# A change to a kernel

A Trainium2 kernel in Tile. Each change is traced through the code before it is run; then its result is given, and at the end why.

## The inputs

From the reference program:

~~~python
D_MODEL = 1024
BATCH = 1
SEQ = 2048
DEPTH = 1
DEC_BATCH = 8
DEC_SEQ = 8
PAST_LEN = 1024
PAGE_SIZE = 128
D_MIX = D_MODEL
HEAD_DIM = 64
ATT_WIDTH = D_MIX // 2
N_HEADS = ATT_WIDTH // HEAD_DIM
N_KV_HEADS = N_HEADS // 2
N_IDX_HEADS = 8
D_IDX = 64
TOPK_MAX = 256
GM_WIDTH = D_MIX - ATT_WIDTH
GM_GROUPS = 8
GM_GROUP_DIM = GM_WIDTH // GM_GROUPS
CHUNK = 128
Q_BLOCK = 128
PLE_DIM = 256
ROPE_THETA = 500000.0
ROPE_FRACTION = 4
EPS = 1e-6
SPLIT_SIZES = (N_HEADS * HEAD_DIM, N_KV_HEADS * HEAD_DIM, N_KV_HEADS * HEAD_DIM,
               N_IDX_HEADS * D_IDX, D_IDX, N_IDX_HEADS, ATT_WIDTH,
               GM_WIDTH, GM_WIDTH, GM_WIDTH)
D_IN = sum(SPLIT_SIZES)
kernel_name = "hybrid_dsa_gmlp_decoder_step"
_first_inputs = setup_inputs
_narrow_inputs = setup_inputs
~~~

The reference program's inputs, by name, type and shape:

~~~text
x_prompt: float32 [1, 2048, 1024]
x_sample: float32 [8, 8, 1024]
cache_k: float32 [1, 80, 128, 4, 64]
cache_v: float32 [1, 80, 128, 4, 64]
cache_idx_k: float32 [1, 80, 128, 64]
page_table: int32 [8, 8]
p_prompt: float32 [1, 1, 2048, 256]
p_sample: float32 [1, 8, 8, 256]
norm_in_g: float32 [1, 1024]
w_in: float32 [1, 1024, 3656]
q_norm_g: float32 [1, 64]
k_norm_g: float32 [1, 64]
ln_v_g: float32 [1, 512]
ln_v_b: float32 [1, 512]
w_s: float32 [1, 8, 128, 128]
b_s: float32 [1, 8, 128]
w_out: float32 [1, 1024, 1024]
ple_norm_g: float32 [1, 1024]
w_ple_gate: float32 [1, 1024, 1024]
w_ple_proj: float32 [1, 256, 1024]
~~~

## The kernel

This version passes the check below. Parts that the changes do not touch are left out, as marked.

~~~python
import math
from contextlib import ExitStack
import numpy as np
import concourse.bass as bass
import concourse.tile as tile
from concourse import mybir
F32 = mybir.dt.float32
F32R = mybir.dt.float32r
BF = mybir.dt.bfloat16
I32 = mybir.dt.int32
U8 = mybir.dt.uint8
AF = mybir.ActivationFunctionType
OP = mybir.AluOpType
AX = mybir.AxisListType.X
PSUM = bass.MemoryType.PSUM
DRAM = bass.MemoryType.DRAM
D = 1024
SEQ = 2048
NB = 16
SB = 16
# ... lines 21 to 23 left out
K = 256
# ... lines 25 to 40 left out
SPS = 0
SY = 8
X_POOL = 0
SPB = 2
EXP = 2048
POOL_EVERY = 1000
POOL_FROM = 8
# ... lines 48 to 96 left out
def bcast(ap, n, parts=128):
    return bass.AP(tensor=ap.tensor, offset=ap.offset, ap=[[0, parts], [1, n]])
class Builder:
# ... lines 100 to 106 left out
    def split(self, hi, lo, src):
        nc = self.nc
        nc.scalar.activation(hi, src, AF.Copy)
        nc.vector.tensor_tensor(lo, src, hi.bitcast(F32), OP.subtract)
    def rope(self, eng, x, rt, h, pool, parts=128):
# ... lines 112 to 120 left out
    def build(self):
        tc, nc = self.tc, self.nc
        with ExitStack() as es:
            self.const = es.enter_context(tc.tile_pool(name="const", bufs=1))
# ... lines 125 to 132 left out
    def setup(self):
# ... lines 134 to 136 left out
        self.ident, self.tri, self.up = mats[:, 0], mats[:, 1], mats[:, 2]
# ... lines 138 to 145 left out
        self.s_q = [d.tile([128, 512], F32, name=f"s_q{b}") for b in range(17)]
# ... lines 147 to 152 left out
    def page_rows(self):
        nc, I, const = self.nc, self.I, self.const
        pt = const.tile([128, 64], I32, name="pt")
        nc.sync.dma_start(pt, bcast(I["page_table"], 64))
        pos = const.tile([128, 1], F32, name="pos")
        nc.gpsimd.iota(pos, pattern=[[0, 1]], base=0, channel_multiplier=1, allow_small_or_imprecise_dtypes=True)
# ... lines 159 to 171 left out
    def phase_a(self, eb):
        tc, nc, I, O = self.tc, self.nc, self.I, self.O
        with ExitStack() as es:
            pool = lambda name, bufs, **kw: es.enter_context(tc.tile_pool(name=name, bufs=bufs, reuse_waits="tile", **kw))
            ei = ExitStack()
            right = lambda name, bufs: ei.enter_context(tc.tile_pool(name=name, bufs=bufs, reuse_waits="tile", side="right"))
# ... lines 178 to 185 left out
            hp = pool("a_h", 6)
            wp = pool("a_w", 2)
            rp = pool("a_raw", 3)
            xp = ei.enter_context(tc.tile_pool(name="a_x", bufs=2, reuse_waits="tile"))
# ... lines 190 to 206 left out
            ident = self.ident
# ... lines 208 to 220 left out
            def split_h(b):
                P = self.rows(b)
                h = x_tiles.pop(b)[:P]
                hh, hl = hT[b]
                for j in range(2):
                    ps = self.tp.tile([128, 4, 128], F32, name="tp")
                    for k in range(4):
                        kk = j * 4 + k
                        nc.tensor.transpose(ps[:, k, :P], h[:, kk * 128:(kk + 1) * 128], ident[:P, :P])
                    s = slice(j * 4, j * 4 + 4)
                    if b == SB:
                        self.split(hh[:, s, 0:64], hh[:, s, 64:128], ps[:, :, 0:64])
                    else:
                        self.split(hh[:, s], hl[:, s], ps)
            def load_w(ci, r):
# ... lines 236 to 239 left out
                for k in range(8):
                    raw = rp.tile([128, 328], F32, name="raw")
                    o = 0
                    for c0, cn in segs:
                        nc.sync.dma_start(raw[:, o:o + cn], I["w_in"][0, k * 128:(k + 1) * 128, c0:c0 + cn])
                        o += cn
                    if r == 0 and ci == 0 and k % 2:
                        nc.scalar.activation(wh[:, k, :n], raw[:, :n], AF.Copy)
                    else:
                        nc.gpsimd.tensor_scalar(wh[:, k, :n], raw[:, :n], 1.0, 1.0, op0=OP.mult, op1=OP.mult)
                    (nc.vector if k < WLO_DVE[r] else nc.gpsimd).tensor_tensor(wl[:, k, :n], raw[:, :n], wh[:, k, :n].bitcast(F32), OP.subtract)
                return wh, wl, n
            def load_out(j):
                wh = wp.tile([128, 8, 328], F32R, name="whi")
                wl = wp.tile([128, 8, 328], F32R, name="wlo")
                for i in range(8):
                    raw = rp.tile([128, 328], F32, name="raw")[:, :256]
                    k, c0 = 4 + i % 4, j * 512 + i // 4 * 256
                    nc.sync.dma_start(raw, I["w_out"][0, k * 128:(k + 1) * 128, c0:c0 + 256])
                    nc.gpsimd.tensor_scalar(wh[:, i, :256], raw, 1.0, 1.0, op0=OP.mult, op1=OP.mult)
                    nc.gpsimd.tensor_tensor(wl[:, i, :256], raw, wh[:, i, :256].bitcast(F32), OP.subtract)
                return wh, wl
            def proj(w, b):
# ... lines 263 to 265 left out
                if b == SB:
# ... lines 267 to 269 left out
                    za = wk.tile([128, 328], F32, name="vt")[:64, :n]
                    nc.scalar.activation(za, z[64:128], AF.Copy)
# ... lines 272 to 284 left out
            def spatial(blocks, g):
                main = [b for b in blocks if b != SB]
                t, n = vslot[main[0]][0], len(main)
                gs = slice(g * 64, g * 64 + 64)
                ps = self.tp.tile([128, 8, 64], F32, name="tp")
                nc.tensor.matmul(ps[:, :n], lhsT=self.wsT[:, g], rhs=t[:, :n, gs], start=True, stop=True)
                nc.scalar.activation(t[:, :n, gs], ps[:, :n], AF.Identity, bias=self.bsT[:, g:g + 1])
                if SB in blocks:
                    v = vn_of(SB)[:, gs]
                    ps = self.tp.tile([128, 8, 64], F32, name="tp")
                    nc.tensor.matmul(ps[:64, 0], lhsT=self.wsS[:, g], rhs=v, start=True, stop=True)
                    nc.scalar.activation(v, ps[:64, 0], AF.Identity, bias=self.bsS[:, g:g + 1])
            def post(name, b, z):
                P = self.rows(b)
                rt = ropet[:, b]
                if name == "x1":
# ... lines 301 to 303 left out
                    else:
                        nc.scalar.activation(self.absw[:P, b], w, AF.Abs, scale=(8 * 64) ** -0.5)
                        nc.scalar.activation(self.sgn[:P, b], w, AF.Sign)
                    kin2 = wk.tile([128, 2, 64], F32, name="kin")[:P]
                    nc.scalar.activation(kin2, z[:, None, 0:64].to_broadcast([P, 2, 64]), AF.Copy)
                    self.rope(nc.vector, kin2, rt, 2, wk, P)
# ... lines 310 to 312 left out
                    def ki_t():
                        ps = self.tp.tile([128, 4, 128], F32, name="tp")
                        nc.tensor.transpose(ps[:, 0, :P], kin2.rearrange("p a d -> p (a d)"), ident[:P, :P])
                        kst = self.ki[:, b, :P]
                        nc.scalar.activation(kst, ps[:, 0, :P], AF.Copy)
                        nc.vector.tensor_tensor(kst[64:128], ps[64:128, 0, :P], kst[64:128].bitcast(F32), OP.subtract)
                    later.append(ki_t)
                if name in ("x1", "x2"):
                    zq = z[:, 72:328] if name == "x1" else z
                    h0 = 0 if name == "x1" else 4
                    qn = wk.tile([128, 4, 64], F32, name="qn", bufs=3)[:P]
                    if b == SB:
                        nc.scalar.activation(qn, zq.rearrange("p (h d) -> p h d", h=4), AF.Copy)
                    else:
                        nc.vector.tensor_tensor(qn, zq.rearrange("p (h d) -> p h d", h=4),
                                                self.absw[:P, b, h0:h0 + 4, None].to_broadcast([P, 4, 64]), OP.mult)
                    self.rope(nc.gpsimd, qn, rt, 4, wk, P)
                    nc.sync.dma_start(self.s_qi[b][:P, h0 * 64:h0 * 64 + 256], qn)
                elif name in ("q0", "q1", "k"):
                    isq = name != "k"
                    zz = z.rearrange("p (h d) -> p h d", h=4)
                    sq = wk.tile([128, 4, 64], F32, name="sq", bufs=1)[:P]
                    st = self.tiny.tile([128, 12], F32, name="qst")[:P]
                    nc.scalar.activation(sq, zz, AF.Square)
                    nc.vector.tensor_reduce(st[:, 0:4], sq, axis=AX, op=OP.add)
                    nc.gpsimd.tensor_scalar(st[:, 4:8], st[:, 0:4], 1.0 / 64, EPS, op0=OP.mult, op1=OP.add)
                    nc.gpsimd.tensor_tensor(st[:, 8:12], st[:, 4:8], self.mhalf[:P], OP.pow)
                    qn = wk.tile([128, 4, 64], F32, name="qn", bufs=3)[:P]
                    nc.scalar.activation(qn, zz, AF.Copy)
                    def scaled():
                        (nc.gpsimd if Q_POOL[r] else nc.vector).tensor_tensor(qn, qn, qkg[:P, 0 if isq else 1, None, :].to_broadcast([P, 4, 64]), OP.mult)
                        nc.vector.tensor_tensor(qn, qn, st[:, 8:12, None].to_broadcast([P, 4, 64]), OP.mult)
                        self.rope(nc.vector, qn, rt, 4, wk, P)
                        if isq:
                            h0 = 0 if name == "q0" else 256
                            nc.sync.dma_start(self.s_q[b][:P, h0:h0 + 256], qn)
                        else:
                            dst = O["k_sample"].rearrange("o a t h d -> (o a t) h d") if b == SB else O["k_prompt"][0, 0, b * 128:(b + 1) * 128]
                            nc.sync.dma_start(dst, qn)
                    later.append(scaled)
                elif name == "v":
                    vt = wk.tile([128, 256], F32, name="vt")[:P]
                    nc.scalar.activation(vt, z, AF.Copy)
                    dst = O["v_sample"].rearrange("o a t h d -> (o a t) (h d)") if b == SB else O["v_prompt"][0, 0, b * 128:(b + 1) * 128].rearrange("t h d -> t (h d)")
                    nc.sync.dma_start(dst, vt)
                elif name in ("ga0", "ga1"):
                    vt = wk.tile([128, 256], F32, name="vt")[:P]
# ... lines 360 to 362 left out
                elif name in ("vm0", "vm1"):
# ... lines 364 to 366 left out
                    if name == "vm1":
                        st = self.tiny.tile([128, 12], F32, name="vst")[:P]
# ... lines 369 to 372 left out
                        def normed():
                            nc.vector.tensor_scalar(v, v, st[:, 6:7], st[:, 9:10], op0=OP.subtract, op1=OP.mult)
# ... lines 375 to 378 left out
                        later.append(normed)
                elif name in ("u0", "u1", "gm0", "gm1"):
                    gt = wk.tile([128, 256], F32, name="vt")[:P]
# ... lines 382 to 391 left out
            def pump(budget):
                credit[0] = min(credit[0], 0.0) + budget
                while credit[0] > 0 and (blocks_due or primed or dots or tops):
                    if not primed and blocks_due and not (dots and active[0] == SB):
                        b = blocks_due.pop(0)
                        primed.append((b, self.sample_idx() if b == SB else self.idx(b)))
                        next(primed[0][1])
                    if not dots and primed and len(tops) < 2:
                        active[0], g = primed.pop()
                        dots.append(g)
                    turn[0] ^= 1
                    l = (dots, tops)[turn[0]]
                    if l:
                        try:
                            v = next(l[0])
                            if isinstance(v, tuple):
                                tops.append(self.topk(*v))
                                v = 0
                            credit[0] -= v
                        except StopIteration:
                            l.pop(0)
# ... lines 413 to 434 left out
            iota = ac.tile([128, SEQ], mybir.dt.int16, name="iota")
            nc.gpsimd.iota(iota, pattern=[[1, SEQ]], base=0, channel_multiplier=0)
# ... lines 437 to 445 left out
            for si, (r, c) in enumerate(seq):
# ... lines 447 to 449 left out
                if name == "vm0":
                    t = vp.tile([128, 6, 512], F32, name="vn")
                    for j, b in enumerate(blocks):
# ... lines 453 to 487 left out
                ps = self.tp.tile([128, 4, 128], F32, name="tp")
# ... lines 489 to 512 left out
            order = list(range(NB)) + [SB]
# ... lines 514 to 534 left out
                            early = self.prep_early(eb, lambda: self.tp.tile([128, 4, 128], F32, name="tp"))
                        if u == FLAG_AT:
                            self.flag(self.tp.tile([128, 4, 128], F32, name="tp")[:, 0])
# ... lines 538 to 551 left out
            ps = self.tp.tile([128, 4, 128], F32, name="tp")
# ... lines 553 to 560 left out
            ps = self.tp.tile([128, 4, 128], F32, name="tp")
# ... lines 562 to 568 left out
        ps = self.tp.tile([128, 4, 128], F32, name="tp")
# ... lines 570 to 583 left out
    def idx(self, b):
        nc, wk, wk2 = self.nc, self.wk, self.wk2
        W = 128 * (b + 1)
        qds = self.load_qi(b)
        yield None
        qh, ql = [], []
        for j in range(2):
            qd = qds[j].rearrange("p h a d -> p h (a d)")
            ps = self.tp.tile([128, 4, 128], F32, name="tp")
            for h in range(4):
                nc.tensor.transpose(ps[:, h], qd[:, h], self.ident)
            qh.append(wk2.tile([128, 4, 128], F32R, name="qih", bufs=3))
            ql.append(wk2.tile([128, 4, 128], F32R, name="qil", bufs=3))
# ... lines 597 to 601 left out
        for c0 in range(0, W, 1024):
            cn = min(1024, W - c0)
            for h in range(8):
                ps = self.dp.tile([128, 1024], F32, name="dots")
                for s0 in range(0, cn, 512):
                    sn = min(512, cn - s0)
# ... lines 608 to 623 left out
    def sample_idx(self):
        nc, wk2, I = self.nc, self.wk2, self.I
        V = nc.vector
        qi = wk2.tile([128, 4, 128], F32R, name="qih", bufs=3).bitcast(F32)
        nc.gpsimd.memset(qi, 0.0)
        qv = qi.rearrange("p a (s h t) -> p a s h t", s=2, h=8)
        qds = self.load_qi(SB)
        yield None
        for j in range(2):
            qd = qds[j].rearrange("p h a d -> p h (a d)")
            ps = self.tp.tile([128, 4, 128], F32, name="tp")
            for h in range(4):
                nc.tensor.transpose(ps[:, h, :64], qd[:, h], self.ident[:64, :64])
            for s2 in range(2):
                hp = slice(s2 * 64, s2 * 64 + 64)
# ... lines 639 to 651 left out
        ps = self.tp.tile([128, 4, 128], F32, name="tp")
# ... lines 653 to 655 left out
        ps = self.tp.tile([128, 4, 128], F32, name="tp")
        kn = wk2.tile([128, 4, 2, 64], F32, name="qid", bufs=2).rearrange("p h a d -> p (h a d)")[:64, :128]
# ... lines 658 to 665 left out
        def fetch(i):
            if i < 8:
                raw = wk2.tile([128, 2, 4, 64], F32, name="sraw")
# ... lines 669 to 675 left out
            ds = self.tp.tile([128, 4, 128], F32, name="tp").rearrange("p a b -> p (a b)")[:, :n]
# ... lines 677 to 697 left out
                    ps = self.tp.tile([128, 4, 128], F32, name="tp")
# ... lines 699 to 713 left out
    def topk(self, b, acc, W, P, tri, diag):
        nc, wk2 = self.nc, self.wk2
        V = nc.vector
# ... lines 717 to 765 left out
        V.tensor_scalar(bel, mm, 0.5, None, op0=OP.is_ge)
# ... lines 767 to 774 left out
        yield W / 128
        V.tensor_tensor(z, z, junk, OP.add)
        v8 = self.tiny.tile([128, 16], F32, name="v8")[:P]
        V.max(v8[:, 0:8], z)
        V.scalar_tensor_tensor(v8[:, 8:16], self.io8[:P], j, v8[:, 0:8], op0=OP.is_equal, op1=OP.mult, accum_out=vj)
        V.tensor_scalar(v8[:, 8:16], self.io8[:P], j, 0.0, op0=OP.is_equal, op1=OP.add, accum_out=ck[:, 0:1])
        V.tensor_scalar(v8[:, 8:16], v8[:, 0:8], vj, 0.0, op0=OP.is_ge, op1=OP.add, accum_out=ck[:, 1:2])
        V.tensor_scalar(v8[:, 8:16], v8[:, 0:8], vj, 0.0, op0=OP.is_gt, op1=OP.add, accum_out=ck[:, 2:3])
# ... lines 783 to 786 left out
        mask = self.bp.tile([128, SEQ], BF, name="bfw")[:P, :W]
        V.tensor_scalar(mask, acc[:P], tf, BIG, op0=OP.is_lt, op1=OP.mult)
        nc.sync.dma_start(self.s_mask[b, :P, :W], mask)
        yield W / 128
    def flag(self, ps):
        nc, V, fp = self.nc, self.nc.vector, self.const
# ... lines 793 to 795 left out
        V.tensor_tensor(e[:, 0], n1, n2, OP.subtract)
        V.tensor_tensor(e[:, 0], e[:, 0], bel, OP.mult)
        V.tensor_tensor(e[:, 0], e[:, 0], n2, OP.add)
        V.tensor_tensor(e[:, 0], e[:, 0], j, OP.subtract)
        V.tensor_tensor(e[:, 0], e[:, 0], bel, OP.subtract)
# ... lines 801 to 805 left out
        sm = fp.tile([128, 2], F32, name="f_sm")
        V.tensor_reduce(sm[:, 0:1], e.rearrange("p a b -> p (a b)"), axis=AX, op=OP.add)
        V.memset(sm[:, 1:2], 1.0)
        nc.tensor.matmul(ps[:1, 0:1], lhsT=sm[:, 0:1], rhs=sm[:, 1:2], start=True, stop=True)
# ... lines 810 to 815 left out
    def exact_select(self, b0, b1):
        tc, nc = self.tc, self.nc
        V = nc.vector
        with ExitStack() as es:
            N = SEQ
            xp = es.enter_context(tc.tile_pool(name="x", bufs=1, reuse_waits="tile"))
# ... lines 822 to 839 left out
            def count(dst, src, thr, op):
                V.tensor_scalar(junk, src, thr, 0.0, op0=op, op1=OP.add, accum_out=dst)
            with tc.For_i(b0, b1, 1) as i:
# ... lines 843 to 849 left out
                for bit in range(30, -1, -1):
# ... lines 851 to 856 left out
                    V.tensor_tensor(a1, a1, a2, OP.subtract)
# ... lines 858 to 870 left out
                V.tensor_scalar(junk, score, xf, BIG, op0=OP.is_le, op1=OP.mult)
                V.scalar_tensor_tensor(junk, e, J, junk, op0=OP.is_ge, op1=OP.mult)
                nc.sync.dma_start(self.s_mask[bass.ds(i, 1), :, :N].rearrange("o p n -> (o p) n"), junk)
    def prep_early(self, eb, psum):
        tc, nc, I, O = self.tc, self.nc, self.I, self.O
        V = nc.vector
        ident = self.ident
        pool = lambda name, bufs: eb.enter_context(tc.tile_pool(name=name, bufs=bufs, reuse_waits="tile", side="right"))
        kv = pool("b_kv", 1)
        io = pool("b_io", 2)
        qp = pool("b_q", 2)
# ... lines 882 to 888 stand in the diff
        V.tensor_scalar(cm[:, 128:], self.tri, -1.0, None, op0=OP.mult)
        kvs, qs = {}, {}
        self.ms, self.prs = {}, {}
        def load_kv(i):
            rows = slice(i * 128, i * 128 + 128)
            k = raw.tile([128, 256], F32, name="b_kr")
            v = raw.tile([128, 256], F32, name="b_vr")
            nc.sync.dma_start(k, O["k_prompt"][0, 0, rows].rearrange("t h d -> t (h d)"))
# ... lines 897 to 906 stand in the diff
            W = 128 * (i + 1)
            if i >= 2:
                self.ms[i] = io.tile([128, SEQ], BF, name="b_mask")[:, :W]
# ... lines 910 to 940 stand in the diff
        load_kv(1)
        load_q(ORDER[0])
        for b in ORDER[:2]:
            if b < 2:
                load_mask(b)
# ... lines 946 to 956 stand in the diff
            yield
        er.close()
    def phase_b(self, eb):
        tc, nc, I, O = self.tc, self.nc, self.I, self.O
        V = nc.vector
        ident = self.ident
        self.fallback()
        for b in ORDER[:2]:
            if b >= 2:
                self.load_mask(b)
        with ExitStack() as es:
            pool = lambda name, bufs, **kw: es.enter_context(tc.tile_pool(name=name, bufs=bufs, reuse_waits="tile", **kw))
            sc = pool("s_c", 1)
# ... lines 970 to 1075 stand in the diff
                    nc.sync.dma_start(self.s_o[i], ga)
# ... lines 1077 to 1085 stand in the diff
                A, B = [], []
                if si < len(steps):
                    i, g = steps[si]
                    A = scores(i, g, prs[i])
                    at = si // 4
                    if g == 1 and at + 2 < NB:
                        self.load_mask(ORDER[at + 2])
                    due.append((si + (LAG_SMALL if i < 7 else LAG), steps[si]))
                while due and due[0][0] <= si:
                    B += values(*due.pop(0)[1])
                if not A and not B:
                    break
                pend = list(tail)
                tail.clear()
                na, nb = len(A), len(B)
                order = sorted([((k + 0.5) / na, 0, f) for k, f in enumerate(A)] +
                               [((k + 0.5) / nb, 1, f) for k, f in enumerate(B)], key=lambda t: t[:2])
                for n, (_, _, f) in enumerate(order):
                    f()
                    if n == min(1, len(order) - 1):
                        for args in pend:
                            out_part(*args)
                    if si >= FILL_AT:
                        fill_n += rate
                        while fill_n >= 1:
                            fill_n -= 1
                            next(fill, None)
                if si < len(steps) and g == 2 and at + 1 < NB:
                    self.prep_q(ORDER[at + 1], psum)
                    if at + 2 < NB:
                        self.load_q(ORDER[at + 2])
            for args in tail:
# ... lines 1118 to 1124 stand in the diff
        q = c.tile([64, 512], F32, name="s_qn")
        nc.sync.dma_start(q, self.s_q[SB][:64])
        kn = c.tile([128, 2, 256], F32, name="s_kpg", bufs=2)[:64, 0]
        nc.sync.dma_start(kn, O["k_sample"].rearrange("o a t h d -> (o a t) (h d)"))
        vn = c.tile([64, 256], F32, name="s_vn")
        nc.sync.dma_start(vn, O["v_sample"].rearrange("o a t h d -> (o a t) (h d)"))
        yield
        q2 = c.tile([64, 2, 2, 2, 64], F32, name="s_ga")
        for p in range(2):
            nc.gpsimd.tensor_copy(q2[:, p].rearrange("n r g d -> n g r d"),
                                  q[:, p * 256:p * 256 + 256].rearrange("n (g r d) -> n g r d", g=2, r=2))
        QS = c.tile([128, 8, 2, 2, 2, 8], F32, name="s_QS")
        nc.gpsimd.memset(QS, 0.0)
        yield
        ps = tp.tile([128, 2, 2, 128], F32, name="b_tp")
        for p in range(2):
            for r in range(2):
                nc.tensor.transpose(ps[:, p, r, :64], q2[:, p, r].rearrange("n g d -> n (g d)"), ident[:64, :64])
        for g in range(2):
            hp = slice(g * 64, g * 64 + 64)
            for p in range(2):
                for r in range(2):
                    V.tensor_copy(QS[hp, :, p, g, r, :], ps[hp, p, r, :64].rearrange("d (s t) -> d s t", s=8))
        yield
        knT = c.tile([128, 2, 64], F32, name="s_knT")
        ps = tp.tile([128, 2, 2, 128], F32, name="b_tp")
        for p in range(2):
            nc.tensor.transpose(ps[:, p, 0, :64], kn[:, p * 128:p * 128 + 128], ident[:64, :64])
        V.tensor_copy(knT, ps[:, :, 0, :64])
        ga = c.tile([64, 512], F32, name="s_ga")
        nc.sync.dma_start(ga, self.s_ga[SB][:64])
        ot = c.tile([128, 2, 2, 64], F32, name="s_ot")
        stt = c.tile([128, 4, 8], F32, name="s_st")
# ... lines 1158 to 1160 left out
        def fetch():
            if todo:
                s, ch = todo.pop(0)
                pg = c.tile([128, 2, 256], F32, name="s_kpg", bufs=2)
                self.pages(pg.rearrange("p k d -> p (k d)"), "cache_k", s, ch, 2)
                pgs.append(pg)
        fetch()
        for hf in range(2):
# ... lines 1169 to 1174 left out
            for ch in range(5):
                n = 256 if ch < 4 else 64
                kTs = {}
                for s4 in range(4):
                    s = hf * 4 + s4
                    if ch < 4:
                        pg = pgs.pop(0)
                        fetch()
                        for p in range(2):
                            ps = tp.tile([128, 2, 2, 128], F32, name="b_tp").rearrange("p a b n -> p (a b n)")
                            for k in range(2):
                                nc.tensor.transpose(ps[:, k * 128:k * 128 + 128], pg[:, k, p * 128:p * 128 + 128], ident)
                            kT = c.tile([128, 256], F32, name="s_kT", bufs=8)
                            nc.scalar.activation(kT.rearrange("d (x k) -> d x k", k=2), ps[:, :256].rearrange("d (k x) -> d x k", k=2), AF.Copy)
# ... lines 1189 to 1195 stand in the diff
                                         rhs=kT, start=True, stop=True, tile_position=(0, s4 * 32))
                    w = stt[:, hf * 2 + p]
                    V.tensor_tensor_reduce(out=SM[p][:, ch * 256:ch * 256 + n], in0=S,
                                           in1=m[:, ch * 256:ch * 256 + n], scale=1.0,
                                           scalar=3.0e38 if ch == 0 else w[:, ch - 1:ch], op0=OP.add, op1=OP.min,
                                           accum_out=w[:, ch:ch + 1])
                    yield
            for p in range(2):
                w = stt[:, hf * 2 + p]
                nc.scalar.activation(SM[p], SM[p], AF.Exp, bias=w[:, 4:5], scale=-1.0, accum_out=w[:, 5:6])
                V.reciprocal(w[:, 6:7], w[:, 5:6])
                nc.gpsimd.tensor_scalar(SM[p], SM[p], w[:, 6:7], 1.0, op0=OP.mult, op1=OP.mult)
            vts = {}
            def vpages(s4):
                for cc in range(2):
                    t = c.tile([128, 4, 256], F32, name="s_vpg", bufs=2)
# ... lines 1212 to 1218 left out
            for kb in range(9):
                kr = 128 if kb < 8 else 64
                ps = tp.tile([128, 2, 2, 128], F32, name="b_tp")
                for p in range(2):
                    if kb < 8:
                        src = SM[p][:, kb // 4 * 512:kb // 4 * 512 + 512].rearrange("r (x k) -> r k x", k=4)[:, kb % 4]
                    else:
                        src = SM[p][:, PAST:]
                    nc.tensor.transpose(ps[:kr, p, 0], src, ident)
                pt = c.tile([128, 2, 128], F32, name="s_pt", bufs=9)
                nc.scalar.activation(pt[:kr], ps[:kr, :, 0], AF.Copy)
                pts.append(pt)
                yield
            for s4 in range(4):
                s = hf * 4 + s4
                o = tp.tile([128, 2, 2, 128], F32, name="b_tp")
                for p in range(2):
                    for kb in range(9):
                        kr = 128 if kb < 8 else 64
                        nc.tensor.matmul(o[:, p, 0, :32], lhsT=vts[s4, kb][:kr, p * 128:p * 128 + 128],
                                         rhs=pts[kb][:kr, p, s4 * 32:s4 * 32 + 32], start=(kb == 0), stop=(kb == 8))
                        if kb % PV_YIELD == PV_YIELD - 1:
# ... lines 1241 to 1243 left out
                for g in range(2):
                    hp = slice(g * 64, g * 64 + 64)
                    V.tensor_copy(ot[hp, :, :, s * 8:s * 8 + 8],
                                  o[hp, :, 0, g * 16:g * 16 + 16].rearrange("d p (r t) -> d p r t", r=2))
                yield
        ps = tp.tile([128, 2, 2, 128], F32, name="b_tp")
        for p in range(2):
            for r in range(2):
                nc.tensor.transpose(ps[:64, p, r], ot[:, p, r], ident)
        mix = c.tile([64, 512], F32, name="s_qn")
        for p in range(2):
            V.tensor_tensor(mix[:, p * 256:p * 256 + 256].rearrange("n (g r d) -> n g r d", g=2, r=2),
                            ps[:64, p].rearrange("n r (g d) -> n g r d", g=2),
                            ga[:, p * 256:p * 256 + 256].rearrange("n (g r d) -> n g r d", g=2, r=2), OP.mult)
        nc.sync.dma_start(self.s_o[SB][:64], mix)
    def phase_c(self):
        tc, nc, I, O = self.tc, self.nc, self.I, self.O
        V = nc.vector
        ident = self.ident
        with ExitStack() as es:
            pool = lambda name, bufs, **kw: es.enter_context(tc.tile_pool(name=name, bufs=bufs, reuse_waits="tile", **kw))
# ... lines 1265 to 1271 left out
            tiny = pool("c_tiny", 4)
            mm = pool("c_mm", 3, space=PSUM)
            tp = pool("c_tp", 2, space=PSUM)
            W = {}
            raw_tiles = {}
            def raw_load(name, k):
                hi, lo = ((wo if name == "w_out" else wp).tile([128, D], F32R, name=f"c_{c}{k}_{name}") for c in "hl")
                W.setdefault(name, []).append((hi, lo))
                raw = raw_tiles[name, k] = raws.tile([128, D], F32, name="c_raw")
                nc.sync.dma_start(raw, I[name][0, k * 128:k * 128 + 128])
            def raw_split(name, k, eh, el):
                hi, lo = W[name][k]
                raw = raw_tiles.pop((name, k))
                if eh is nc.scalar:
                    nc.scalar.activation(hi, raw, AF.Copy)
                else:
                    eh.tensor_scalar(hi, raw, 1.0, 1.0, op0=OP.mult, op1=OP.mult)
                el.tensor_tensor(lo, raw, hi.bitcast(F32), OP.subtract)
            blocks = ORDER[:8] + [SB] + ORDER[8:]
            st, pls = {}, {}
            def load(b):
                P = self.rows(b)
                mix = pre.tile([128, 512], F32, name="c_mix", bufs=2)[:P]
# ... lines 1295 to 1343 left out
            def stage1b(b):
# ... lines 1345 to 1349 left out
                sq = tiny.tile([128, 4], F32, name="c_st")[:P]
# ... lines 1351 to 1435 left out
~~~

## The check

Each version is built for the chip and then run in the instruction-level simulator with its race detector on. The run must end, and the outputs must be finite and agree with the reference within bounds. A version can fail by a data race, a semaphore race, a deadlock, NaN or inf, wrong values, a read of memory that it has not written, or a refusal by the build. The simulator fills memory that was never written with NaN and refuses most reads of bytes that still belong to an earlier tile. Tile gives a tile its slot at its first write; tiles of one tag take their slots in the order in which the code first writes them, while other ready work may be reordered; a deadlock over slots is found when the kernel is built.

## Change 1, to the kernel above

~~~diff
--- before.py
+++ after.py
@@ -882,7 +882,8 @@
         tiny = pool("b_tiny", 3)
         er = ExitStack()
         raw = er.enter_context(tc.tile_pool(name="b_raw", bufs=2, reuse_waits="tile", side="right"))
-        Kst = self.Kst = [kv.tile([128, 4, 512], F32R, name=f"Kst{c}") for c in range(4)]
+        Kh = self.Kh = [kv.tile([128, 2, 512], F32R, name=f"Kh{c}") for c in range(4)]
+        Kl = self.Kl = [kv.tile([128, 2, 512], F32R, name=f"Kl{c}") for c in range(4)]
         Vst = self.Vst = kv.tile([128, NB, 4, 2, 64], F32R, name="Vst")
         cm = kv.tile([128, 256], BF, name="cm")
         V.memset(cm[:, :128], 0.0)
@@ -897,10 +898,9 @@
             nc.sync.dma_start(v, O["v_prompt"][0, 0, rows].rearrange("t h d -> t (h d)"))
             kvs[i] = (k, v)
         def load_q(i):
-            q = io.tile([128, 8, 2, 64], F32, name="b_qr", bufs=1)
+            q = io.tile([128, 512], F32, name="b_qr", bufs=1)
             ga = io.tile([128, 512], F32, name="b_ga")
-            for a in range(2):
-                nc.sync.dma_start(q[:, :, a], self.s_q[i].rearrange("t (h d) -> t h d", h=8))
+            nc.sync.dma_start(q, self.s_q[i])
             nc.sync.dma_start(ga, self.s_ga[i])
             qs[i] = (q, ga)
         def load_mask(i):
@@ -910,31 +910,26 @@
                 nc.sync.dma_start(self.ms[i], self.s_mask[i, :, :W])
             else:
                 self.ms[i] = cm[:, 256 - W:]
-        kds = {}
-        def twice(i):
-            kds[i] = raw.tile([128, 4, 2, 64], F32, name="b_kd")
-            nc.scalar.copy(kds[i], kvs[i][0].rearrange("p (h d) -> p h d", h=4)[:, :, None, :].to_broadcast([128, 4, 2, 64]))
         def prep_kv(i, psum):
-            k, v = kds.pop(i), kvs.pop(i)[1]
+            k, v = kvs.pop(i)
             ps = psum()
-            for g in range(4):
-                nc.tensor.transpose(ps[:, g], k[:, g].rearrange("p a d -> p (a d)"), ident)
-            ks = Kst[i // 4][:, :, (i % 4) * 128:(i % 4) * 128 + 128]
-            nc.scalar.activation(ks, ps, AF.Copy)
-            V.tensor_tensor(ks[64:128], ps[64:128], ks[64:128].bitcast(F32), OP.subtract)
+            for p in range(2):
+                nc.tensor.transpose(ps[:, p], k[:, p * 128:p * 128 + 128], ident)
+            at = slice((i % 4) * 128, (i % 4) * 128 + 128)
+            self.split(Kh[i // 4][:, :, at], Kl[i // 4][:, :, at], ps[:, 0:2])
             vv = v.rearrange("p (g d) -> p g d", g=4)
             nc.gpsimd.tensor_scalar(Vst[:, i, :, 0], vv, 1.0, 1.0, op0=OP.mult, op1=OP.mult)
             nc.gpsimd.tensor_tensor(Vst[:, i, :, 1], vv, Vst[:, i, :, 0].bitcast(F32), OP.subtract)
         def prep_q(i, psum):
             q, ga = qs.pop(i)
-            qh = qp.tile([128, 8, 128], F32R, name="b_qh")
-            ql = qp.tile([128, 8, 128], F32R, name="b_ql")
-            for j in range(2):
-                ps = psum()
-                for h in range(4):
-                    nc.tensor.transpose(ps[:, h], q[:, j * 4 + h].rearrange("p a d -> p (a d)"), ident)
-                self.split(qh[:, j * 4:j * 4 + 4], ql[:, j * 4:j * 4 + 4], ps)
-            stt = tiny.tile([128, 8, 6], F32, name="b_st")
+            qh = qp.tile([128, 4, 128], F32R, name="b_qh")
+            ql = qp.tile([128, 4, 128], F32R, name="b_ql")
+            qv = q.rearrange("t (p s r d) -> t p r s d", p=2, s=2, r=2)
+            ps = psum()
+            for j in range(4):
+                nc.tensor.transpose(ps[:, j], qv[:, j // 2, j % 2], ident)
+            self.split(qh, ql, ps)
+            stt = tiny.tile([128, 2, 2, 2, 6], F32, name="b_st")
             self.prs[i] = (qh, ql, ga, stt)
         self.load_q, self.load_mask, self.prep_q = load_q, load_mask, prep_q
         load_kv(0)
@@ -946,11 +941,8 @@
         yield
         prep_q(ORDER[0], psum)
         load_q(ORDER[1])
-        twice(0)
         yield
         for i in range(NB):
-            if i + 1 < NB:
-                twice(i + 1)
             prep_kv(i, psum)
             if i + 2 < NB:
                 load_kv(i + 2)
@@ -970,106 +962,93 @@
             smp = pool("b_sm", LAG_SM)
             ptp = pool("b_pt", 2 + PV_LAG)
             wk = pool("b_wk", 2)
-            tp = pool("b_tp", 6 - SPB - SPS, space=PSUM)
-            sps = pool("b_sps", SPS, space=PSUM) if SPS else tp
-            sp = pool("b_s", SPB, space=PSUM)
-            op = pool("b_o", 2, space=PSUM)
-            Kst, Vst, ms, prs = self.Kst, self.Vst, self.ms, self.prs
+            tp = pool("b_tp", 3, space=PSUM)
+            sp = pool("b_s", 2, space=PSUM)
+            op = pool("b_o", 1, space=PSUM)
+            Kh, Kl, Vst, ms, prs = self.Kh, self.Kl, self.Vst, self.ms, self.prs
             psum = lambda: tp.tile([128, 4, 128], F32, name="b_tp")
             self.pairs = 0
             def scores(i, g, pr):
                 qh, ql, ga, stt = pr
                 m = ms[i]
                 W = 128 * (i + 1)
-                out, units = [], []
-                for r in range(2):
-                    h = 2 * g + r
-                    if W > SEQ // 2:
-                        sm = smp.tile([128, SEQ], F32, name="b_sm")[:, :W]
-                    else:
-                        if r == 0:
-                            both = smp.tile([128, 2, SEQ // 2], F32, name="b_sm")
-                        sm = both[:, r, :W]
-                    out.append(sm)
-                    def chunk(c, h=h, sm=sm):
-                        c0, cn = c * 512, min(512, W - c * 512)
-                        ps = sp.tile([128, 512], F32, name="b_s")[:, :cn]
-                        rhs = Kst[c][:, g, :cn]
-                        nc.tensor.matmul(ps, lhsT=qh[:, h], rhs=rhs, start=True, stop=False)
-                        nc.tensor.matmul(ps, lhsT=ql[:, h], rhs=rhs, start=False, stop=True)
-                        V.tensor_tensor_reduce(out=sm[:, c0:c0 + cn], in0=ps, in1=m[:, c0:c0 + cn], scale=1.0,
-                                               scalar=3.0e38 if c == 0 else stt[:, h, c - 1:c], op0=OP.add, op1=OP.min,
-                                               accum_out=stt[:, h, c:c + 1])
-                    def expo(e, h=h, sm=sm):
-                        part = sm[:, e * EXP:min(W, e * EXP + EXP)]
-                        c = -(-W // 512) - 1
-                        nc.scalar.activation(part, part, AF.Exp, bias=stt[:, h, c:c + 1], scale=-1.0,
-                                             accum_out=stt[:, h, 4 + e:5 + e])
-                        if e:
-                            V.tensor_tensor(stt[:, h, 4:5], stt[:, h, 4:5], stt[:, h, 5:6], OP.add)
-                    ne = -(-W // EXP)
-                    units += [(lambda c=c, f=chunk: f(c)) for c in range(-(-W // 512) - 1)]
-                    units += [lambda f=chunk, e=expo: (f(-(-W // 512) - 1), e(0))]
-                    if ne > 1:
-                        units += [lambda e=expo: e(1)]
+                p, r = g // 2, g % 2
+                if W > SEQ // 2:
+                    out = [smp.tile([128, SEQ], F32, name="b_sm")[:, :W] for _ in range(2)]
+                else:
+                    both = smp.tile([128, 2, SEQ // 2], F32, name="b_sm")
+                    out = [both[:, s, :W] for s in range(2)]
                 sms[i, g] = out
-                return units
+                nc_ = -(-W // 1024)
+                def chunk(c):
+                    c0, cn = c * 1024, min(1024, W - c * 1024)
+                    pss = [sp.tile([128, 1024], F32, name="b_s")[:, :cn] for _ in range(2)]
+                    for s0 in range(0, cn, 512):
+                        sn = min(512, cn - s0)
+                        kh, kl = (t[(c0 + s0) // 512][:, p, :sn] for t in (Kh, Kl))
+                        for n, (lhs, rhs) in enumerate(((qh, kh), (qh, kl), (ql, kh))):
+                            for s in range(2):
+                                hp = slice(s * 64, s * 64 + 64)
+                                nc.tensor.matmul(pss[s][:, s0:s0 + sn], lhsT=lhs[hp, g], rhs=rhs[hp],
+                                                 start=(n == 0), stop=(n == 2))
+                    for s in range(2):
+                        w = stt[:, p, s, r]
+                        V.tensor_tensor_reduce(out=out[s][:, c0:c0 + cn], in0=pss[s], in1=m[:, c0:c0 + cn], scale=1.0,
+                                               scalar=3.0e38 if c == 0 else w[:, c - 1:c], op0=OP.add, op1=OP.min,
+                                               accum_out=w[:, c:c + 1])
+                        if c == nc_ - 1:
+                            nc.scalar.activation(out[s], out[s], AF.Exp, bias=w[:, c:c + 1], scale=-1.0, accum_out=w[:, 4:5])
+                return [(lambda c=c: chunk(c)) for c in range(nc_)]
             def values(i, g):
                 n = i + 1
+                p = g // 2
                 box = {}
                 def pair(k0):
                     sm2 = sms[i, g]
                     if k0 == 0:
-                        box["o"] = op.tile([128, 4, 128], F32, name="b_o")
+                        box["o"] = op.tile([128, 2, 2, 128], F32, name="b_o")
                     o = box["o"]
                     kn = min(2, n - k0)
                     ps = tp.tile([128, 2, 2, 128], F32, name="b_tp")
                     for k in range(kn):
-                        for r in range(2):
-                            nc.tensor.transpose(ps[:, k, r], sm2[r][:, (k0 + k) * 128:(k0 + k) * 128 + 128], ident)
-                    pt = ptp.tile([128, 2, 4, 128], F32R, name="b_pt")
-                    self.pairs += 1
-                    if i < POOL_FROM or self.pairs % POOL_EVERY:
-                        self.split(pt[:, :kn, 0:2], pt[:, :kn, 2:4], ps[:, :kn])
-                    else:
-                        pf = ptp.tile([128, 2, 2, 128], F32, name="b_pf", bufs=1)[:, :kn]
-                        nc.scalar.activation(pf, ps[:, :kn], AF.Copy)
-                        nc.gpsimd.tensor_scalar(pt[:, :kn, 0:2], pf, 1.0, 1.0, op0=OP.mult, op1=OP.mult)
-                        nc.gpsimd.tensor_tensor(pt[:, :kn, 2:4], pf, pt[:, :kn, 0:2].bitcast(F32), OP.subtract)
+                        for s in range(2):
+                            nc.tensor.transpose(ps[:, k, s], sm2[s][:, (k0 + k) * 128:(k0 + k) * 128 + 128], ident)
+                    pt = ptp.tile([128, 2, 2, 2, 128], F32R, name="b_pt")
+                    self.split(pt[:, :kn, :, 0], pt[:, :kn, :, 1], ps[:, :kn])
                     late = box.setdefault("pv", [])
                     if len(late) == PV_LAG:
                         late.pop(0)()
                     def pv():
                         for k in range(kn):
                             kb = k0 + k
-                            nc.tensor.matmul(o.rearrange("p a b -> p (a b)"),
-                                             lhsT=Vst[:, kb, g].rearrange("p a d -> p (a d)"),
-                                             rhs=pt[:, k].rearrange("p a b -> p (a b)"), start=(kb == 0), stop=(kb == n - 1))
+                            for s in range(2):
+                                nc.tensor.matmul(o[:, s].rearrange("p a b -> p (a b)"),
+                                                 lhsT=Vst[:, kb, 2 * p + s].rearrange("p a d -> p (a d)"),
+                                                 rhs=pt[:, k, s].rearrange("p a b -> p (a b)"),
+                                                 start=(kb == 0 and s == 0), stop=(kb == n - 1), skip_group_check=True)
                     late.append(pv)
                 def last():
                     for f in box["pv"]:
                         f()
                     o = box["o"]
                     sms.pop((i, g))
-                    x = wk.tile([128, 4, 128], F32, name="b_x")
-                    if X_POOL:
-                        nc.scalar.activation(x, o, AF.Copy)
-                        nc.gpsimd.tensor_tensor(x[:, 0:2], x[:, 2:4], x[:, 0:2], OP.add)
-                    else:
-                        nc.scalar.activation(x[:, 0:2], o[:, 0:2], AF.Copy)
-                        V.tensor_tensor(x[:, 0:2], o[:, 2:4], x[:, 0:2], OP.add)
-                    tail.append((i, g, x, o))
+                    x = wk.tile([128, 2, 128], F32, name="b_x")
+                    nc.scalar.activation(x, o[:, :, 0], AF.Copy)
+                    V.tensor_tensor(x, o[:, :, 1], x, OP.add)
+                    tail.append((i, g, x))
                 return [(lambda k0=k0: pair(k0)) for k0 in range(0, n, 2)] + [last]
-            def out_part(i, g, x, o):
-                for r in range(2):
-                    nc.tensor.transpose(o[:, r], x[:, r], ident)
+            def out_part(i, g, x):
+                p, r = g // 2, g % 2
+                o = tp.tile([128, 2, 2, 128], F32, name="b_tp")[:, 0]
+                for s in range(2):
+                    nc.tensor.transpose(o[:, s], x[:, s], ident)
                 ga, stt = prs[i][2:]
                 mv = wk.tile([128, 2, 2, 64], F32, name="b_mix")
-                nc.scalar.activation(mv, o[:, 0:2].rearrange("p r (a d) -> p r a d", a=2), AF.Copy)
+                nc.scalar.activation(mv, o.rearrange("p s (a d) -> p s a d", a=2), AF.Copy)
                 nc.gpsimd.tensor_tensor(mv[:, :, 0], mv[:, :, 0], mv[:, :, 1], OP.add)
-                rs = stt[:, 2 * g:2 * g + 2]
+                rs = stt[:, p, :, r]
                 V.reciprocal(rs[:, :, 5:6], rs[:, :, 4:5])
-                gv = ga[:, g * 128:g * 128 + 128].rearrange("p (h d) -> p h d", h=2)
+                gv = ga[:, p * 256:p * 256 + 256].rearrange("t (s r d) -> t s r d", s=2, r=2)[:, :, r]
                 nc.gpsimd.tensor_tensor(gv, gv, rs[:, :, 5:6].to_broadcast([128, 2, 64]), OP.mult)
                 nc.gpsimd.tensor_tensor(gv, mv[:, :, 0], gv, OP.mult)
                 if g == 3:
@@ -1077,9 +1056,9 @@
                     prs.pop(i)
             steps = [(i, g) for i in ORDER for g in range(4)]
             sms, obs, tail = {}, {}, []
-            fill = self.sample_attention(sc, sp, sps)
+            fill = self.sample_attention(sc, tp)
             fill_n = 0.0
-            parts = lambda b: 2 * -(-(b + 1) // 4) + -(-(b + 1) // 2) + 1
+            parts = lambda b: -(-(b + 1) // 8) + -(-(b + 1) // 2) + 1
             rate = FILL / (sum(4 * parts(b) for b in ORDER) - FILL_AT * parts(ORDER[0]))
             due = []
             for si in range(len(steps) + max(LAG, LAG_SMALL)):
@@ -1118,7 +1097,7 @@
                 out_part(*args)
             for _ in fill:
                 pass
-    def sample_attention(self, c, sp, tp):
+    def sample_attention(self, c, tp):
         tc, nc, I, O = self.tc, self.nc, self.I, self.O
         V = nc.vector
         ident = self.ident
@@ -1189,7 +1168,7 @@
                             kTs[s4, p] = kT
                             yield
                 for p in range(2):
-                    S = sp.tile([128, 512], F32, name="b_s")[:, :n]
+                    S = tp.tile([128, 2, 2, 128], F32, name="b_tp").rearrange("p a b n -> p (a b n)")[:, :n]
                     for s4 in range(4):
                         kT = kTs[s4, p] if ch < 4 else knT[:, p]
                         nc.tensor.matmul(S[s4 * 32:s4 * 32 + 32], lhsT=QS[:, hf * 4 + s4, p].rearrange("p g r t -> p (g r t)"),
~~~

### Trace

1. Hunks in order.
   - `Kst` (4 tiles of [128,4,512]) becomes `Kh`, `Kl` (4+4 tiles of [128,2,512]).
   - `load_q`: `b_qr` is now [128,512], with one DMA.
   - `twice` and tag `b_kd` are gone. `prep_kv` transposes raw `k` twice and splits. `prep_q` makes four transposes through `qv`; `b_qh`/`b_ql` are halved; `b_st` is [128,2,2,2,6].
   - The calls of `twice` are removed.
   - Pools: `b_tp` 3, `b_s` 2 (tiles of 1024), `b_o` 1.
   - `scores` has units of 1024 columns and 64-row matmuls. `values` has two products into one `b_o` bank, `b_pt` [128,2,2,2,128], and no `b_pf`. `b_x` is [128,2,128]. `out_part` takes a `b_tp` tile.
   - `sample_attention(sc, tp)`: `S` comes from `b_tp`. `parts` changes.

2. Space. K storage was 4·4·512·4 = 32768 bytes per partition; it is now 8·2·512·4 = 32768. `b_qr`, `b_qh`, `b_ql` and `b_x` shrink, `b_kd` goes, and `b_pt` stays at 4096. PSUM: 3·1 + 2·2 + 1·1 = 8 banks, exactly the eight of the chip. The old phase B total was 4+2+2 = 8, so the phase had all eight before as well.

3. Head mapping. `qv = q.rearrange("t (p s r d) -> t p r s d")` gives head 4p+2s+r, and kv head 2p+s owns heads 2(2p+s)+r, the same number. `ps[:, j]` with j=2p+r has partitions (s d). K is transposed from `k[:, p*128:p*128+128]`, also (s d) for kv heads 2p, 2p+1. `lhs[hp, g]` has g=2p+r=j. For g=3, s=1: head 7, kv head 3. The mapping holds.

4. Is the operand `qv[:, j // 2, j % 2]` legal? It is [128,2,64] with steps 128 and 1, not mergeable into one free dimension. Dim 0 steps one row, and later dims are element steps, which a tensor operand's encoding can carry. The count is 128, matching 128 output partitions. The kernel feeds `rhs=t[:, :n, gs]` as a multi-dimension moving operand, but every printed transpose source is one free dimension, and the sample path copies `q` into `q2` first. No printed line shows a builder shape check on a transpose. It remains the least supported operand, without a stated fault.

5. Preparation order. `prep_kv(0)` pops k written by `load_kv(0)`. `load_kv(2)` comes after `prep_kv(0)`, and 2 `b_kr` slots hold i and i+1. Only `ps[:, 0:2]` is written and only that is read by `self.split(...)`. Middle i=7: `Kh[1]`, columns 384..511. Last i=15: `Kh[3]`, columns 384..511. Every column read later is written. No waits were attached by hand to the removed `twice`; its buffers are gone with it, and the direct reads of k are tracked.

6. Scores, block i=0: W=128, one chunk, cn=sn=128. i=10: W=1408, chunks 1024 and 384, with `(c0+s0)//512` giving 0, 1, 2. i=15: chunks of 1024, indices 0..3, each matmul 512 columns in one bank. Products are qh·kh, qh·kl, ql·kh; only ql·kl is lost, a product of two rounding remainders.

7. Do the two row tiles collide? Partitions 0–63 and 64–127 are different row tiles, and the Trainium skill's PSUM page says two of them may not write one bank at once. s=0 writes `pss[0]` and s=1 writes `pss[1]`, separate two-bank tiles. When a later chunk takes a slot, its former contents were read by `V.tensor_tensor_reduce`, which itself waited for the former matmuls. Each `start=(n == 0)` opens a group in its own bank. That closes it.

8. The reduce reads [128,1024] across two banks with one PSUM input; the mask is in SBUF. `w` columns 0 and 1 hold running minima, column 4 the sum, column 5 the reciprocal: six columns suffice. The exponent runs only at `c == nc_ - 1` on all of `out[s]`, after both chunks. Its bias is `w[:, c:c + 1]`, the final minimum.

9. Values. Is the second group in the `b_o` bank destroyed? kb=0, s=0 starts and clears bits over the whole bank on all four quadrants. kb=0, s=1 has start False and finds its columns 256..511 clear, so it overwrites. From kb=1 on both add. For i=0, n=1: start then overwrite, both with stop. This is the idiom the skill's PSUM page allows: disjoint columns, first flag only once. Both matmuls depend on the same `pt` split, and TensorE keeps queue order. Nothing lets s=1 go ahead of s=0, and `Vst` is already full.

10. One `b_o` slot: does it deadlock? `box["o"]` is requested at k0=0 but first written in a `pv`. `last()` runs all late `pv`s and reads `o` into `x` before the next group's units in B. `out_part` no longer needs `o`. So one is live at a time. `b_x` keeps its two slots, with the same lifetime through `tail` as before.

11. Three `b_tp` slots: in code order the sample's `o` can stay live across yields, taking one. `pair` fills and splits at once, `out_part` fills and copies at once, and `S` is consumed by the reduce before its yield. At most two are live together, leaving one spare. `b_s` needs exactly two, both from one chunk, drained in the same unit. `b_pt` has PV_LAG+1 live against `2 + PV_LAG`. Score tiles: two per step for W>1024, one otherwise, as before. Their readers still finish in the same step's last pair, so the demand on LAG_SM is unchanged, though its value is not printed.

12. Output. `x` has (a d) partitions and s free; hi and lo of P are added by `V.tensor_tensor(x, o[:, :, 1], x, ...)`, one PSUM input. After the transpose, `mv[:, s, a, d]` adds the V halves. `gv` picks heads 4p+2s+r; `rs = stt[:, p, :, r]` matches. At g==3 all eight heads of `ga` are done, since `out_part` runs in g order.

13. Sample `S`: 512 columns, n=256 or 64, four matmuls into four quadrants of one bank, all written before the reduce. `parts`: i=15 gives 2+8+1=11, equal to 2 units plus 9. Total 4·112 = 448; the denominator stays positive for any modest FILL_AT (value not printed). The trailing `for _ in fill` drains any remainder.

14. `skip_group_check=True` only relaxes a group check; its acceptance is not shown on printed lines. Together with step 4 this leaves refusal by the build as the residual risk. The riskiest data access is the s=1 accumulation in the shared `b_o` bank, closed by `start=(kb == 0 and s == 0)`. Forecast: the version passes.

Verdict before the run: it passes the check (chance of passing: 83 in 100).

### Result

The version was refused by the build.

~~~text
AssertionError: matmul: the stationary operand (lhsT) lowers to [[512, 128], [128, 2], [1, 64]], which must be a [K, M] pattern with exactly one free dimension (got 3 dims including the partition dim); slice or rearrange lhsT so its free dims merge (the compiler back end: "RHS AP can only have one free dimension")
  line 128, in build: self.phase_a(eb)
  line 531, in phase_a: next(early, None)
  line 942, in prep_early: prep_q(ORDER[0], psum)
  line 930, in prep_q: nc.tensor.transpose(ps[:, j], qv[:, j // 2, j % 2], ident)
~~~

## Trying a fix

The message gives the stationary operand of the transpose in `prep_q` as [[512, 128], [128, 2], [1, 64]]: 128 partitions, then two free dimensions, where one is required. In `qv`, fixing p and r leaves s with step 2·64 = 128 and d with count 64 and step 1, so each pair skips the other r's 64 columns and cannot merge. The added `qv` line sets this off; step 4 likened the operand to a multi-dimension moving operand, but the refused one is `lhsT`. A repair can put heads 4p+r and 4p+2+r side by side. Placing them in `load_q` needs no further tile or engine copy and leaves `s_q` unchanged for the sample path. The other printed transposes of the change take contiguous 128-column sources.

~~~diff
--- before.py
+++ after.py
@@ -899,7 +899,10 @@
             kvs[i] = (k, v)
         def load_q(i):
-            q = io.tile([128, 512], F32, name="b_qr", bufs=1)
+            q = io.tile([128, 2, 2, 2, 64], F32, name="b_qr", bufs=1)
             ga = io.tile([128, 512], F32, name="b_ga")
-            nc.sync.dma_start(q, self.s_q[i])
+            for p in range(2):
+                for s in range(2):
+                    c0 = (2 * p + s) * 128
+                    nc.sync.dma_start(q[:, p, :, s], self.s_q[i][:, c0:c0 + 128].rearrange("t (r d) -> t r d", r=2))
             nc.sync.dma_start(ga, self.s_ga[i])
             qs[i] = (q, ga)
@@ -925,8 +928,7 @@
             qh = qp.tile([128, 4, 128], F32R, name="b_qh")
             ql = qp.tile([128, 4, 128], F32R, name="b_ql")
-            qv = q.rearrange("t (p s r d) -> t p r s d", p=2, s=2, r=2)
             ps = psum()
             for j in range(4):
-                nc.tensor.transpose(ps[:, j], qv[:, j // 2, j % 2], ident)
+                nc.tensor.transpose(ps[:, j], q[:, j // 2, j % 2].rearrange("t s d -> t (s d)"), ident)
             self.split(qh, ql, ps)
             stt = tiny.tile([128, 2, 2, 2, 6], F32, name="b_st")
~~~

Four DMAs place column (4p+2s+r)·64 at `q[:, p, r, s]`, so s and d merge into one dimension of 128 and every head keeps its place. The tile stays at 2048 bytes per partition, and the four writes cover it completely. The permuted copies keep three dimensions, as the former `load_q` did. Phase B was never reached by the failed build: its 64-row matmuls, `skip_group_check` and three `b_tp` slots could still hold a second fault, but none is visible. Chance of passing: 79 in 100.

The patched version passed the check.

The build accepts the transposes, and the patched version passes the check; it was not run on a chip. The patch cures the fault for the check. It gives up the change's single load of `q` in `load_q`: four DMAs now fill the tile. The same order could instead be made by a copy before the transpose, as the sample path does with `q2`.

## Why change 1 failed

The rule comes from the builder's assertion: a transpose lowers to a matmul with the data as `lhsT`, and that operand may have one free dimension only, so whatever follows the partition dimension has to merge. Before the change, `load_q` stored each head twice in a row, and `prep_q` merged the pair with "p a d -> p (a d)", a single run of 128 columns.

On a chip. The build refuses this version, so no program exists and nothing reaches a chip.

The trace in hindsight. Step 4 went wrong. It worked out the operand correctly, "[128,2,64] with steps 128 and 1, not mergeable into one free dimension", then let it through because "later dims are element steps, which a tensor operand's encoding can carry". That describes operands in general; that the stationary operand has the same freedom was assumed, unchecked. The supporting line `rhs=t[:, :n, gs]` is a moving operand and says nothing of `lhsT`.

The code gave strong hints, and step 4 saw them: the sample path copies `q` into `q2` with "n (g r d) -> n g r d" before transposing `q2[:, p, r]`, and the other printed sources have one free dimension. Step 14 then named step 4 as a risk of refusal, yet the forecast stayed at a pass.

The shared `b_o` bank of step 9, the three `b_tp` slots of step 11 and the `skip_group_check=True` of step 14 are unchanged in the patched version, which passes.

To carry over. When a change feeds a rearranged or sliced view to a TensorE transpose or as `lhsT`, write out its steps and counts and check that everything after the partition dimension merges into one. A multi-dimension `rhs` elsewhere in the kernel is no evidence for the stationary side.
